# A change to a kernel

A Trainium2 kernel in Tile. Each change is traced through the code before it is run; then its result is given, and at the end why.

## The inputs

From the reference program:

~~~python
D_MODEL = 2048
BATCH = 1
SEQ = 256
DEPTH = 2
EPS = 1e-6
D_A = D_MODEL // 2
CONV_WIDTH = 31
D_B = D_MODEL // 2
CHUNK = 128
HEAD_DIM_B = 128
N_HEADS_B = D_B // HEAD_DIM_B
D_IN_AB = 2 * D_A + 2 * D_B
POOL_WINDOWS = (2, 4, 8, 16)
N_POOL_GROUPS = len(POOL_WINDOWS)
D_POOL_GROUP = D_MODEL // N_POOL_GROUPS
D_FF = -(-8 * D_MODEL // (3 * 256)) * 256
N_MOD = 6
N_EVEN = (DEPTH + 1) // 2
N_ODD = DEPTH // 2
kernel_name = "hybrid_conv_gmlp_pool_adaln_trunk"
_first_inputs = setup_inputs
_narrow_inputs = setup_inputs
~~~

The reference program's inputs, by name, type and shape:

~~~text
x: float32 [1, 256, 2048]
c: float32 [1, 2048]
ada_w: float32 [2, 2048, 12288]
ada_b: float32 [2, 12288]
norm_mix_g: float32 [2, 2048]
norm_ffn_g: float32 [2, 2048]
ab_w_in: float32 [1, 2048, 4096]
a_conv_w: float32 [1, 31, 1024]
a_conv_b: float32 [1, 1024]
a_norm_g: float32 [1, 1024]
a_norm_b: float32 [1, 1024]
b_norm_g: float32 [1, 1024]
b_norm_b: float32 [1, 1024]
b_w_s: float32 [1, 8, 128, 128]
b_bias: float32 [1, 8, 128]
ab_w_out: float32 [1, 2048, 2048]
pool_w: float32 [1, 4, 512, 512]
pool_scale: float32 [1, 2048]
ffn_w1: float32 [2, 2048, 5632]
ffn_w3: float32 [2, 2048, 5632]
ffn_w2: float32 [2, 5632, 2048]
final_g: float32 [2048]
~~~

## The kernel

This version passes the check below. Parts that the changes do not touch are left out, as marked.

~~~python
from contextlib import ExitStack
import concourse.bass as bass
import concourse.tile as tile
from concourse import mybir
from concourse.masks import make_identity
from concourse._compat import with_exitstack
F32 = mybir.dt.float32
F32R = mybir.dt.float32r
AF = mybir.ActivationFunctionType
ALU = mybir.AluOpType
PSUM = bass.MemoryType.PSUM
P = 128
D = 2048
KT = D // P
T = 256
NB = T // P
DFF = 5632
DH = D // 2
HT = DH // P
CW = 31
PADA = CW - 1
PADC = 16
EPS = 1e-6
RAW, HL = 12, 4
RATES = 1.28, 0.71, 0.5, 1.0, 1.0
PE2 = False
PE3 = True
FILL = 5
SOON = 100
WINDOWS = (2, 4, 8, 16)
SH1, SC1, G1, SH2, SC2, G2 = range(6)
class Trunk:
    def __init__(self, ctx, tc, ins, out):
        self.ctx, self.tc, self.nc = ctx, tc, tc.nc
        self.i, self.out = ins, out
        self.bg = []
        self.credit = 0.0
        self.late = []
        self.fill = []
        def pool(name, bufs, **kw):
            return ctx.enter_context(tc.tile_pool(name=name, bufs=bufs, **kw))
        self.cpool = pool("const", 1)
        self.xpool = pool("resid", 1)
        self.apool = pool("act", 1)
        self.rawp = pool("raw", RAW)
        self.hip = pool("whi", HL)
        self.lop = pool("wlo", HL)
        self.accp = pool("acc", 1)
        self.gp = pool("gate", 2)
        self.wk = pool("work", 2)
        self.mmp = pool("mmp", 4, space=PSUM)
        self.tpp = pool("tpp", 2, space=PSUM)
        self.adap = pool("adap", 1, space=PSUM)
        self.msp = pool("msp", 1, space=PSUM)
    def consts(self):
        nc, c = self.nc, self.cpool
        i = self.i
        cs = self.wk.tile([KT, P], F32, name="cs", tag="t", bufs=3)
        nc.sync.dma_start(out=cs, in_=i["c"].rearrange("a (k p) -> (a k) p", p=P))
        warm = c.tile([P, 1], F32, name="warm")
        nc.vector.memset(warm, 0.0)
        nc.scalar.activation(warm, warm, AF.Silu)
        self.ident = c.tile([P, P], F32, name="ident")
        make_identity(nc, self.ident)
        self.identr = c.tile([P, P], F32R, name="identr")
        nc.vector.tensor_copy(self.identr, self.ident)
        self.ones = c.tile([P, P], F32, name="ones")
        nc.vector.memset(self.ones, 1.0)
        self.mhalf = c.tile([P, 1], F32, name="mhalf")
        nc.gpsimd.memset(self.mhalf, -0.5)
        self.pick = c.tile([P, 1], F32, name="pick")
        nc.gpsimd.memset(self.pick, 0.0)
        for j in range(4):
            nc.gpsimd.memset(self.pick[32 * j : 32 * j + 1, :], 1.0)
        ps = self.msp.tile([P, 512], F32, name="ps_c", tag="ms")
        nc.tensor.transpose(ps[:, :KT], cs, self.ident[:KT, :KT])
        self.cond = c.tile([P, KT], F32, name="cond")
        nc.scalar.activation(self.cond, ps[:, :KT], AF.Silu)
        stage = self.wk.tile([P, P], F32, name="stage", tag="t", bufs=3)
        nc.vector.memset(stage, 0.0)
        rows = {}
        r = 0
        def put(name, ap, n):
            nonlocal r
            nc.scalar.dma_start(out=stage[r : r + n, :], in_=ap)
            rows[name] = r
            r += n
        put("mix_g", i["norm_mix_g"].rearrange("l (k p) -> (l k) p", p=P), 2 * KT)
        put("ffn_g", i["norm_ffn_g"].rearrange("l (k p) -> (l k) p", p=P), 2 * KT)
        put("conv_b", i["a_conv_b"].rearrange("l (k p) -> (l k) p", p=P), HT)
        put("a_g", i["a_norm_g"].rearrange("l (k p) -> (l k) p", p=P), HT)
        put("a_b", i["a_norm_b"].rearrange("l (k p) -> (l k) p", p=P), HT)
        put("b_bias", i["b_bias"].rearrange("l h t -> (l h) t"), HT)
        ps = self.msp.tile([P, 512], F32, name="ps_c", tag="ms")
        nc.tensor.transpose(ps[:, :P], stage, self.ident)
        cols = c.tile([P, P], F32, name="cols")
        nc.vector.tensor_copy(cols, ps[:, :P])
        self.col = lambda name, k: cols[:, rows[name] + k : rows[name] + k + 1]
        self.cols = lambda name, k, n: cols[:, rows[name] + k : rows[name] + k + n]
        self.adab = c.tile([P, 2, 6 * KT], F32, name="adab")
        for l in range(2):
            st = self.wk.tile([P, P], F32, name="st_b", tag="t", bufs=3)
            nc.scalar.dma_start(out=st[: 6 * KT, :], in_=i["ada_b"][l].rearrange("(k p) -> k p", p=P))
            ps = self.msp.tile([P, 512], F32, name="ps_b", tag="ms")
            nc.tensor.transpose(ps[:, : 6 * KT], st[: 6 * KT, :], self.ident[: 6 * KT, : 6 * KT])
            nc.vector.tensor_copy(self.adab[:, l, :], ps[:, : 6 * KT])
    def bands(self, tiles):
        nc = self.nc
        self.band = {}
        for w, t in zip(WINDOWS, tiles):
            nc.gpsimd.memset(t[:, :3, :], 1.0 / w)
            for n in range(w - 1):
                nc.gpsimd.memset(t[:, 0, n : n + 1], 1.0 / (n + 1))
            for part, off in ((0, 0), (1, P), (2, 0)):
                nc.gpsimd.affine_select(
                    out=t[:, part, :], in_=t[:, part, :], compare_op=ALU.is_ge, fill=0.0,
                    base=w - 1 - off, pattern=[[-1, P]], channel_multiplier=1,
                )
                if part != 1:
                    nc.gpsimd.affine_select(
                        out=t[:, part, :], in_=t[:, part, :], compare_op=ALU.is_ge, fill=0.0,
                        base=0, pattern=[[1, P]], channel_multiplier=-1,
                    )
                    nc.gpsimd.tensor_tensor(t[:, part, :], t[:, part, :], self.ident, op=ALU.subtract)
            self.band[w] = t
            ps = self.msp.tile([P, P], F32, name="ps_bs", tag="ms")
            nc.tensor.matmul(ps, self.ones, t[:, 0, :], start=True, stop=True)
            nc.vector.tensor_copy(t[:, 3, :], ps)
    def load_rows(self, src):
        t = self.wk.tile([P, 512], F32, name="brow", tag="brow", bufs=1)
        self.nc.gpsimd.memset(t, 0.0)
        n = src.shape[0] // 512
        self.nc.sync.dma_start(out=t[0 : 32 * n : 32, :], in_=src.rearrange("(j n) -> j n", n=512))
        return t
    def split(self, raw):
        nc = self.nc
        hi = self.hip.tile([P, 2, 512], F32R, name="hi", tag="hi")
        lo = self.lop.tile([P, 2, 512], F32R, name="lo", tag="lo")
        nc.scalar.copy(hi, raw)
        nc.vector.tensor_tensor(lo, raw, hi.bitcast(F32), op=ALU.subtract)
        for _ in range(FILL):
            self.filler()
        return hi, lo
    def filler(self):
        while self.fill:
            try:
                next(self.fill[0])
                return
            except StopIteration:
                self.fill.pop(0)
    def load(self, w, row0, col0):
        raw = self.rawp.tile([P, 2, 512], F32, name="raw", tag="raw")
        self.nc.sync.dma_start(
            out=raw,
            in_=w[row0 : row0 + 256, col0 : col0 + 512].rearrange("(k p) n -> p k n", p=P),
        )
        return raw
    def load_wide(self, w, row0, col0):
        raw = self.rawp.tile([P, 2, 512], F32, name="raw", tag="raw")
        wide = raw.rearrange("p a n -> p (a n)")
        self.nc.sync.dma_start(out=wide, in_=w[row0 : row0 + P, col0 : col0 + DH])
        return raw, wide
    def unit(self, w, row0, col0, act, ps, first, last, mid=None):
        raws = [self.load(w, row0 + 256 * h, col0) for h in range(2)]
        for h in range(2):
            if h == 1 and mid is not None:
                mid()
            hi, lo = self.split(raws[h])
            for b in range(NB):
                self.products(hi, lo, h, act, b, ps, first)
            for b in range(NB):
                self.products_lo(hi, lo, h, act, b, ps, last)
        self.after_unit()
    def products(self, hi, lo, h, act, b, ps, first):
        nc = self.nc
        for k in range(2):
            kk = 2 * h + k
            nc.tensor.matmul(ps[b], act[b][0][:, kk, :], hi[:, k, :], start=first and kk == 0, stop=False)
            nc.tensor.matmul(ps[b], act[b][1][:, kk, :], hi[:, k, :], start=False, stop=False)
    def products_lo(self, hi, lo, h, act, b, ps, last):
        for k in range(2):
            kk = 2 * h + k
            self.nc.tensor.matmul(
                ps[b], act[b][0][:, kk, :], lo[:, k, :], start=False, stop=last and kk == 3
            )
    def block(self, cells, hooks={}):
        parts = []
# ... lines 188 to 198 left out
        for _ in cells:
            self.after_unit()
    def cells(self, w, rows, col0, acts, ps):
        n = len(rows)
        return [(w, r, col0, a, ps, u == 0, u == n - 1) for u, (r, a) in enumerate(zip(rows, acts))]
    def chain(self, cells):
        for c in cells:
            self.unit(*c)
    def tail(self, cells, resid, entry):
        self.block(
            cells,
            {
                (1, 0): [lambda: self.soon(resid, 0), lambda: self.soon(entry.start, 0)],
                (1, 2 * len(cells) - 1): [lambda: self.soon(entry.prep, 0, 0)],
            },
        )
        self.soon(resid, 1)
        self.soon(entry.start, 1)
    def soon(self, f, *args):
        with self.tc.high_priority(SOON):
            f(*args)
    def after_unit(self):
        late, self.late = self.late, []
        for f in late:
            f()
        self.tick()
    def banks(self):
        return [self.mmp.tile([P, 512], F32, name=f"mm{b}", tag="mm") for b in range(NB)]
    def tick(self):
        self.credit += self.rate
        while self.credit >= 1.0 and self.bg:
            self.credit -= 1.0
            self.step()
        if not self.bg:
            self.credit = 0.0
    def step(self):
        try:
            next(self.bg[0])
        except StopIteration:
            self.bg.pop(0)
            if self.bg:
                self.step()
    def finish(self, gens):
        while any(g in self.bg for g in gens):
            self.step()
        self.credit = 0.0
    def add(self, *gens):
        self.bg.extend(gens)
        return gens
    def mod(self, l, v, on_pe, then):
        nc = self.nc
        w = self.i["ada_w"][l]
        if on_pe:
            ps = self.adap.tile([P, 512], F32, name="ps_ada", tag="ada")
# ... lines 253 to 261 left out
        else:
            ps = None
            for hh in range(2):
                acc = self.accp.tile([P, DH], F32, name="acc", tag="acc")
                for _ in self.weighed(acc, l, v * D + DH * hh):
                    yield
                if ps is None:
                    ps = self.adap.tile([P, 512], F32, name="ps_ada", tag="ada")
                for j in range(2):
                    o = 32 * (2 * hh + j)
                    nc.tensor.matmul(
                        ps[o : o + 32, :], self.ones[:, :32], acc[:, 512 * j : 512 * j + 512],
                        start=True, stop=True, skip_group_check=True,
                    )
                if hh == 0:
                    yield
        rows = self.wk.tile([P, 512], F32, name="rows", tag="rows", bufs=1)
        nc.vector.tensor_tensor(
            rows, ps, self.load_rows(self.i["ada_b"][l, v * D : (v + 1) * D]), op=ALU.add
        )
        then(rows)
        yield
    def weighed(self, acc, l, col0):
        nc = self.nc
        for u in range(KT // 2):
            for k in (2 * u, 2 * u + 1):
                raw = self.load_wide(self.i["ada_w"][l], k * P, col0)[1]
                if k == 0:
                    nc.vector.tensor_scalar(acc, raw, self.cond[:, 0:1], None, op0=ALU.mult)
                else:
                    nc.vector.scalar_tensor_tensor(
                        acc, raw, self.cond[:, k : k + 1], acc, op0=ALU.mult, op1=ALU.add
                    )
            if u < KT // 2 - 1:
                yield
    def mod_full(self, l, v, dst, gname=None, halves=(0, 1)):
        for hh in halves:
            acc = self.accp.tile([P, DH], F32, name="acc", tag="acc")
            for _ in self.weighed(acc, l, v * D + DH * hh):
                yield
            self.put_cols([(acc, self.ones[:, :1])], HT, l, v, HT * hh, dst, gname)
            yield
    def mod_cols(self, l, v, q, on_pe, dst, gname=None):
        nc = self.nc
        if on_pe:
            acc = self.adap.tile([P, 512], F32, name="ps_ada", tag="ada")
        else:
            acc = self.accp.tile([P, 512], F32, name="accq", tag="acc")
        for u in range(4):
            raws = [self.load(self.i["ada_w"][l], 512 * u + 256 * h, v * D + 512 * q) for h in range(2)]
            for j in range(4):
                k = 4 * u + j
                if on_pe:
                    nc.tensor.matmul(
                        acc[32 * j : 32 * j + 32, :], self.cond[:, k : k + 1].to_broadcast([P, 32]), raws[j // 2][:, j % 2, :],
                        start=u == 0, stop=u == 3, skip_group_check=True,
                    )
                elif k == 0:
                    nc.vector.tensor_scalar(acc, raws[j // 2][:, j % 2, :], self.cond[:, 0:1], None, op0=ALU.mult)
                else:
                    nc.vector.scalar_tensor_tensor(
                        acc, raws[j // 2][:, j % 2, :], self.cond[:, k : k + 1], acc, op0=ALU.mult, op1=ALU.add
                    )
            if u < 3:
                yield
        if on_pe:
            rows = self.wk.tile([P, 512], F32, name="rows", tag="rows", bufs=1)
            nc.scalar.copy(rows, acc)
            parts = [(rows, self.pick)]
        else:
            parts = [(acc, self.ones[:, :1])]
        yield
        self.put_cols(parts, 4, l, v, 4 * q, dst, gname)
        yield
    def put_cols(self, parts, n, l, v, k0, dst, gname):
        nc = self.nc
        ps = self.msp.tile([P, 512], F32, name="ps_col", tag="ms")
        for a in range(n):
            for u, (src, one) in enumerate(parts):
                nc.tensor.matmul(
                    ps[:, a : a + 1], src[:, P * a : P * a + P], one,
                    start=u == 0, stop=u == len(parts) - 1,
                )
        bias = self.adab[:, l, v * KT + k0 : v * KT + k0 + n]
        if gname is None:
            nc.vector.tensor_tensor(dst[:, k0 : k0 + n], ps[:, :n], bias, op=ALU.add)
        else:
            t = self.wk.tile([P, KT], F32, name="sc", tag="sc")
            nc.vector.tensor_tensor(t[:, :n], ps[:, :n], bias, op=ALU.add)
            nc.vector.scalar_tensor_tensor(
                dst[:, k0 : k0 + n], t[:, :n], 1.0, self.cols(gname, l * KT + k0, n),
                op0=ALU.add, op1=ALU.mult,
            )
    def to_bcast(self, rows, dst, n=4):
        nc = self.nc
        hi = self.wk.tile([P, 512], F32R, name="rhi", tag="t", bufs=3)
        lo = self.wk.tile([P, 512], F32R, name="rlo", tag="t", bufs=3)
        self.split_act(rows, hi, lo)
        for j in range(n):
            ps = self.msp.tile([P, 512], F32, name="ps_bc", tag="ms")
            one = self.identr[:, 32 * j : 32 * j + 1].to_broadcast([P, P])
            nc.tensor.matmul(ps, one, hi, start=True, stop=False)
            nc.tensor.matmul(ps, one, lo, start=False, stop=True)
            nc.scalar.copy(dst[:, 512 * j : 512 * j + 512], ps)
    def norm_cols(self, e, l, sc, sh, gname):
        e.parts = [
            self.add(self.mod_cols(l, sc, q, True, e.gs, gname), self.mod_cols(l, sh, q, q == 0, e.sh))
            for q in range(4)
        ]
    def bcast(self, l, v, on_pe, dst, times=None):
        def then(rows):
            if times is not None:
                self.nc.vector.tensor_tensor(rows, rows, self.load_rows(times), op=ALU.mult)
            self.to_bcast(rows, dst)
        return self.mod(l, v, on_pe, then)
    def sumsq(self, b, q):
        if q == 0:
            self.ss[b] = self.wk.tile([P, 4], F32, name="ss", tag=f"ss{b}")
        junk = self.wk.tile([P, 512], mybir.dt.bfloat16, name="junk", tag="junk", bufs=1)
        self.nc.scalar.activation(
            junk, self.x[b][:, 512 * q : 512 * q + 512], AF.Square, accum_out=self.ss[b][:, q : q + 1]
        )
    def rstd(self, b):
        nc = self.nc
        s = self.wk.tile([P, 1], F32, name="s", tag=f"s{b}")
        nc.vector.tensor_reduce(s, self.ss[b], axis=mybir.AxisListType.X, op=ALU.add)
        m = self.wk.tile([P, 1], F32, name="m", tag=f"m{b}")
        nc.vector.tensor_scalar(m, s, 1.0 / D, EPS, op0=ALU.mult, op1=ALU.add)
        r = self.wk.tile([P, 1], F32, name="r", tag=f"r{b}")
        nc.gpsimd.tensor_tensor(r, m, self.mhalf, op=ALU.pow)
        return r
    def transposed(self, b, q, r):
        nc = self.nc
        xr = self.wk.tile([P, 512], F32, name="xr", tag="t", bufs=3)
        nc.vector.tensor_scalar(xr, self.x[b][:, 512 * q : 512 * q + 512], r, None, op0=ALU.mult)
        ps = self.tpp.tile([P, 4, P], F32, name="tp", tag="tp")
        for a in range(4):
            nc.tensor.transpose(ps[:, a, :], xr[:, P * a : P * a + P], self.ident)
        return ps
    def act_tiles(self, b, q):
        hi = self.apool.tile([P, 4, P], F32R, name=f"ah{b}{q}")
        lo = self.apool.tile([P, 4, P], F32R, name=f"al{b}{q}")
        return hi, lo
    def split_act(self, src, hi, lo):
        self.nc.scalar.copy(hi, src)
        self.nc.vector.tensor_tensor(lo, src, hi.bitcast(F32), op=ALU.subtract)
    def scaled(self, src, q, b, gs, sh):
        nc = self.nc
        h = self.wk.tile([P, 4, P], F32, name="h32", tag="h32")
        for a in (0, 2, 1, 3):
            k = 4 * q + a
            g, t = gs[:, k : k + 1], sh[:, k : k + 1]
            if a < 2:
                nc.scalar.activation(h[:, a, :], src[:, a, :], AF.Identity, scale=g, bias=t)
            else:
                nc.vector.tensor_scalar(h[:, a, :], src[:, a, :], g, t, op0=ALU.mult, op1=ALU.add)
        hi, lo = self.act_tiles(b, q)
        self.split_act(h, hi, lo)
        return hi, lo
    def prep_norm(self, e, b, q):
        e.act[q][b] = self.scaled(self.transposed(b, q, e.r[b]), q, b, e.gs, e.sh)
    def prep_late(self, e, b, q):
        (self.prep_norm if q < 3 else self.prep_plain)(e, b, q)
    def prep_plain(self, e, b, q):
        t = self.apool.tile([P, 4, P], F32, name=f"xT{b}{q}", tag=f"al{b}{q}")
        self.nc.scalar.copy(t, self.transposed(b, q, e.r[b]))
        e.act[q][b] = t
    def advance(self, g, n):
        for _ in range(n if g in self.bg else 0):
            next(g, None)
    def close(self, g):
        if g in self.bg:
            for _ in g:
                pass
            self.bg.remove(g)
    def between(self, gens, slot):
        for g in gens:
            if slot < 4:
                self.advance(g, 1)
            elif slot == 4:
                self.close(g)
    def started(self, e, w_cols, rate, then=None):
        self.rate = 0.0
        ps = [self.banks(), self.banks()]
        ps.append([self.tpp.tile([P, 512], F32, name=f"mt{b}", tag="tp") for b in range(NB)])
        for g in e.parts[0]:
            self.close(g)
        for q in range(4):
            e.act[q] = [self.scaled(e.act[q][b], q, b, e.gs, e.sh) for b in range(NB)]
            nxt = e.parts[q + 1] if q < 3 else ()
            for u, (w, col0) in enumerate(w_cols):
                self.unit(
                    w, 512 * q, col0, e.act[q], ps[u], q == 0, q == 3, lambda: self.between(nxt, 2 * u)
                )
                self.between(nxt, 2 * u + 1)
            if q == 0 and then is not None:
                then()
        self.rate = rate
        return ps
    def begun(self, e, w_cols, rest):
        self.soon(e.prep, 0, 1)
        ps = [self.banks(), self.banks()]
        cells = [[(w, 512 * q, c, None, None, q == 0, q == 3) for q in range(4)] for w, c in w_cols]
        def at(n, q):
            w, row, c, _, _, first, last = cells[n][q]
            return w, row, c, e.act[q], ps[n], first, last
        late = [(1, 0), (1, 1), (0, 2), (1, 2), (0, 3), (1, 3)]
        slots = [(0, 2), (0, 3), (1, 0), (1, 1), (1, 2), (1, 3)]
        self.block(
            [at(0, 0), at(0, 1)], {at: [lambda c=c: self.soon(e.prep, *c)] for at, c in zip(slots, late)}
        )
        self.unit(*at(0, 2))
        self.chain([at(1, q) for q in range(3)])
        ps.append([self.tpp.tile([P, 512], F32, name=f"mt{b}", tag="tp") for b in range(NB)])
        self.chain([at(2, q) for q in range(3)])
        self.finish(rest)
        e.act[3] = [self.scaled(e.act[3][b], 3, b, e.gs, e.sh) for b in range(NB)]
        self.chain([at(n, 3) for n in range(3)])
        return ps
    def to_act(self, src, hi, lo):
        nc = self.nc
        ps = self.tpp.tile([P, 4, P], F32, name="tp", tag="tp")
        for a in range(4):
            nc.tensor.transpose(ps[:, a, :], src[:, P * a : P * a + P], self.ident)
        nc.scalar.copy(hi, ps)
        nc.vector.tensor_tensor(lo, ps, hi.bitcast(F32), op=ALU.subtract)
    def residual(self, ps, g, q, b, squares):
        nc = self.nc
        t = self.wk.tile([P, 512], F32, name="gy", tag="t", bufs=3)
        xs = self.x[b][:, 512 * q : 512 * q + 512]
        nc.vector.tensor_tensor(t, ps, g[:, 512 * q : 512 * q + 512], op=ALU.mult)
        nc.vector.tensor_tensor(xs, xs, t, op=ALU.add)
        if squares:
            self.sumsq(b, q)
    def mixer_ab(self, e, nxt):
        nc, i = self.nc, self.i
        with ExitStack() as s:
            p = s.enter_context(self.tc.tile_pool(name="ab", bufs=1))
            aT = p.tile([P, HT, PADA + T], F32, name="aT")
            nc.gpsimd.memset(aT[:, :, :PADA], 0.0)
            wcT = p.tile([P, HT, P], F32, name="wcT")
            cw = p.tile([P, HT, 32], F32, name="cw")
            bgb = self.gp.tile([P, D], F32, name="bgb", tag="gate")
            bg, bb = bgb[:, :DH], bgb[:, DH:]
            w_in = i["ab_w_in"][0]
            raw = p.tile([P, 4, 512], F32, name="prm", tag="v")
            ws = raw[:, :2, :].rearrange("p a (h s) -> p (a h) s", s=P)
            cwr = raw[:, 2:, :].rearrange("p a n -> p (a n)")
            nrm = p.tile([P, 2, 512], F32, name="nrm", tag="co")
            nc.gpsimd.memset(nrm, 0.0)
            nc.scalar.dma_start(out=ws, in_=i["b_w_s"][0].rearrange("h t s -> t h s"))
            nc.scalar.dma_start(out=cwr[:CW, :], in_=i["a_conv_w"][0])
            for n, name in enumerate(("b_norm_g", "b_norm_b")):
                nc.scalar.dma_start(out=nrm[0:64:32, n, :], in_=i[name][0].rearrange("(j n) -> j n", n=512))
            def params():
                nc.gpsimd.affine_select(
                    out=ws, in_=ws, compare_op=ALU.is_ge, fill=0.0, base=0,
                    pattern=[[0, HT], [-1, P]], channel_multiplier=1,
                )
                for hh in range(2):
                    ps = self.msp.tile([P, 4, P], F32, name="tp", tag="ms")
                    for a in range(4):
                        nc.tensor.transpose(ps[:, a, :], ws[:, 4 * hh + a, :], self.ident)
                    nc.vector.tensor_copy(wcT[:, 4 * hh : 4 * hh + 4, :], ps)
                    ps = self.msp.tile([P, 4, P], F32, name="tp", tag="ms")
                    for a in range(4):
                        k = 4 * hh + a
                        nc.tensor.transpose(ps[:, a, :CW], cwr[:CW, k * P : k * P + P], self.ident[:CW, :CW])
                    nc.vector.tensor_copy(cw[:, 4 * hh : 4 * hh + 4, :CW], ps[:, :, :CW])
                self.to_bcast(nrm[:, 0, :], bg, 2)
                self.to_bcast(nrm[:, 1, :], bb, 2)
            for b in range(NB):
                e.start(b)
                for q in range(4):
                    e.prep(b, q)
            held = self.started(e, [(w_in, 0), (w_in, DH), (w_in, 512)], RATES[0], params)
            act = e.act
            co = p.tile([P, HT, T], F32, name="co", tag="co")
            vv = p.tile([P, NB, DH], F32, name="vv", tag="v")
            v = [vv[:, b, :] for b in range(NB)]
            def proj(col0):
                ps = self.banks()
                self.chain(self.cells(w_in, range(0, D, 512), col0, act, ps))
                return ps
            mixT = [[None] * NB for _ in range(4)]
            done = []
            def conv(k0):
                for t0 in (k0, k0 + 2):
                    for j in range(CW):
                        for k in (t0, t0 + 1):
                            src = aT[:, k, j : j + T]
                            if j == 0:
                                nc.vector.tensor_scalar(
                                    co[:, k, :], src, cw[:, k, 0:1], self.col("conv_b", k),
                                    op0=ALU.mult, op1=ALU.add,
                                )
                            else:
                                nc.vector.scalar_tensor_tensor(
                                    co[:, k, :], src, cw[:, k, j : j + 1], co[:, k, :],
                                    op0=ALU.mult, op1=ALU.add,
                                )
                            yield
            def norm_a():
                ms = self.msp.tile([P, T], F32, name="ps_ln", tag="ms")
                for k in range(HT):
                    nc.tensor.matmul(ms, self.ones, co[:, k, :], start=k == 0, stop=k == HT - 1)
                mean = p.tile([P, T], F32, name="mean")
                nc.scalar.mul(mean, ms, 1.0 / DH)
                yield
                sq = p.tile([P, HT, T], F32, name="sq", tag="v")
# ... lines 572 to 576 left out
                ms = self.msp.tile([P, NB], F32, name="ps_var", tag="ms")
# ... lines 578 to 584 left out
                rv = p.tile([P, NB], F32, name="rv")
# ... lines 586 to 588 left out
                rw = p.tile([P, NB, P], F32, name="rw")
                nc.vector.tensor_copy(rw, rv.unsqueeze(2).to_broadcast([P, NB, P]))
                ms = self.msp.tile([P, T], F32, name="ps_rstd", tag="ms")
# ... lines 592 to 608 left out
            def gated(q, pv, pg):
                for b in range(NB):
                    sg = self.wk.tile([P, 512], F32, name="sg", tag="s1")
                    nc.scalar.activation(sg, pg[b], AF.Sigmoid)
                    at = self.wk.tile([P, 512], F32, name="at", tag="hm")
                    nc.vector.tensor_tensor(at, sg, pv[b], op=ALU.mult)
                    def post(at=at, q=q, b=b):
                        ps = self.msp.tile([P, 4, P], F32, name="tp", tag="ms")
                        for a in range(4):
                            nc.tensor.transpose(ps[:, a, :], at[:, P * a : P * a + P], self.ident)
                        nc.scalar.copy(aT[:, 4 * q : 4 * q + 4, PADA + b * P : PADA + (b + 1) * P], ps)
                    self.late.append(post)
# ... lines 621 to 628 left out
            for b in range(NB):
                st = self.wk.tile([P, 2, nc.vector.BN_STATS_DIM], F32, name="st", tag="st")
                for q in range(2):
                    nc.vector.bn_stats(out=st[:, q, :], in_=v[b][:, 512 * q : 512 * q + 512])
                mv = self.wk.tile([P, nc.vector.BN_AGGR_DIM], F32, name="mv", tag="mv")
                nc.vector.bn_aggr(out=mv, in_=st)
                m = self.wk.tile([P, 1], F32, name="m", tag=f"m{b}")
# ... lines 636 to 640 left out
            def mix(b):
                for hh in range(2):
                    ps = self.tpp.tile([P, 4, P], F32, name="tp", tag="tp")
                    for a in range(4):
                        h = 4 * hh + a
                        nc.tensor.matmul(ps[:, a, :], wcT[:, h, :], v[b][:, h * P : h * P + P], start=True, stop=True)
                    for a in range(4):
                        h = 4 * hh + a
                        nc.scalar.activation(
                            v[b][:, h * P : h * P + P], ps[:, a, :], AF.Identity, bias=self.col("b_bias", h)
                        )
            self.late.append(lambda: [mix(b) for b in range(NB)])
            for q in range(2):
                pu = proj(D + 512 * q)
                for b in range(NB):
                    bo = self.wk.tile([P, 512], F32, name="bo", tag="hm")
# ... lines 657 to 666 left out
                    def resid(b):
                        self.residual(ps[b], self.g1, n, b, half == 0)
# ... lines 669 to 679 left out
    def mix_tiles(self, b, q):
        hi = self.apool.tile([P, 4, P], F32R, name=f"mh{b}{q}", tag=f"ah{b}{q}")
        lo = self.apool.tile([P, 4, P], F32R, name=f"ml{b}{q}", tag=f"al{b}{q}")
        return hi, lo
    def prep_pool(self, e, b, g):
        nc = self.nc
        gs, sh = e.gs, e.sh
        band = self.band[WINDOWS[g]]
        if b == 0:
            e.sums = self.wk.tile([P, 4], F32, name="sums", tag="sums")
# ... lines 690 to 692 left out
        t = self.wk.tile([P, 512], F32, name="xc", tag=("s1", "hm")[b])
        nc.vector.tensor_scalar(t, self.x[b][:, 512 * g : 512 * g + 512], e.r[b], None, op0=ALU.mult)
        e.xc[b] = t
        ps = self.tpp.tile([P, 4, P], F32, name="tp", tag="tp")
# ... lines 697 to 702 left out
        pl = self.wk.tile([P, 4, P], F32, name="h32", tag="h32")
# ... lines 704 to 714 left out
        hi, lo = self.mix_tiles(b, g)
        self.split_act(pl, hi, lo)
        e.act[g][b] = (hi, lo)
    def mixer_c(self, e, nxt):
        for g in range(4):
            ps = self.banks()
            cells = self.cells(self.i["pool_w"][0, g], (0,), 0, (e.act[g],), ps)
            def resid(b):
                self.residual(ps[b], self.g1, g, b, True)
# ... lines 724 to 732 left out
    def ffn(self, p, l, e, nxt, gen_g2, rest):
# ... lines 734 to 737 left out
        held = {}
# ... lines 739 to 750 left out
        def up(which, n):
            if (which, n) in held:
                return held.pop((which, n))
            ps = self.banks()
            cells = self.cells(w1 if which == 1 else w3, range(0, D, 512), 512 * n, act, ps)
            self.chain(cells)
            return ps
        posts = []
        for gi, grp in enumerate(groups):
            hid = []
            for ci, n in enumerate(grp):
# ... lines 762 to 766 left out
                for b in range(NB):
                    t = self.wk.tile([P, 512], F32, name="s1", tag="s1")
# ... lines 769 to 772 left out
                for b in range(NB):
                    hm = self.wk.tile([P, 512], F32, name="hm", tag="hm")
                    nc.vector.tensor_tensor(hm, s1[b], p3[b], op=ALU.mult)
                    hi = p.tile([P, 4, P], F32R, name=f"hh{b}{ci}", tag=f"hh{b}{ci}")
                    lo = p.tile([P, 4, P], F32R, name=f"hl{b}{ci}", tag=f"hl{b}{ci}")
# ... lines 778 to 784 left out
            elif gi == 2 and l == 0:
                spare = "hh03", "hh13", "hl03", "hl13"
                self.bands([p.tile([P, 4, P], F32, name=f"band{t}", tag=t) for t in spare])
            for n in range(4):
                ps = self.banks()
                last = gi == len(groups) - 1
                cells = self.cells(w2, [512 * m for m in grp], 512 * n, hid, ps)
                def resid(b):
                    self.residual(ps[b], self.g2, n, b, last)
                if last and n == 3:
                    self.chain(cells[:-2])
                    self.tail(cells[-2:], resid, nxt)
                    break
                self.chain(cells)
                for b in range(NB):
                    resid(b)
                    if last and l == 1:
                        xs = self.x[b][:, 512 * n : 512 * n + 512]
                        nc.vector.tensor_tensor(xs, xs, self.fg[:, 512 * n : 512 * n + 512], op=ALU.mult)
    def finish_out(self, b, r):
        nc = self.nc
        x, fg = self.x[b], self.fg
        nc.vector.scalar_tensor_tensor(x[:, 1536:], x[:, 1536:], r, fg[:, 1536:], op0=ALU.mult, op1=ALU.mult)
        nc.scalar.activation(x[:, :DH], x[:, :DH], AF.Copy, scale=r)
        nc.vector.tensor_scalar(x[:, DH:1536], x[:, DH:1536], r, None, op0=ALU.mult)
        for q, eng in ((1, nc.sync), (0, nc.scalar)):
            sl = slice(DH * q, DH * q + DH)
            eng.dma_start(out=self.out[0, b * P : (b + 1) * P, sl], in_=x[:, sl])
    def gate(self):
        return self.gp.tile([P, D], F32, name="gate", tag="gate")
    def run(self):
        nc, i = self.nc, self.i
        self.ss = [None] * NB
        self.consts()
        self.x = []
        for b in range(NB):
            xb = self.xpool.tile([P, D], F32, name=f"x{b}")
            nc.sync.dma_start(out=xb, in_=i["x"][0, b * P : (b + 1) * P, :])
            self.x.append(xb)
            for q in range(4):
                self.sumsq(b, q)
        def cols(name):
            return self.cpool.tile([P, KT], F32, name=name)
        mix0 = Entry(self, self.prep_plain, cols("gs01"), cols("sh00"))
        ffn0 = Entry(self, self.prep_plain, cols("gs04"), cols("sh03"))
        mix1 = Entry(self, self.prep_pool, cols("gs11"), cols("sh10"))
        ffn1 = Entry(self, self.prep_late, cols("gs14"), cols("sh13"))
        last = Entry(self, None, None, None)
        self.norm_cols(mix0, 0, SC1, SH1, "mix_g")
        self.finish(mix0.parts[0][:1])
        self.g1 = self.gate()
        self.gen_g1 = self.add(self.bcast(0, G1, True, self.g1))
        scale = [self.mod_cols(0, SC2, q, True, ffn0.gs, "ffn_g") for q in range(4)]
        shift = [self.mod_cols(0, SH2, q, False, ffn0.sh) for q in range(4)]
        self.add(*scale, *shift)
        ffn0.parts = list(zip(scale, shift))
        self.mixer_ab(mix0, ffn0)
        self.g2 = self.gate()
        g2 = self.add(self.bcast(0, G2, False, self.g2))
        with ExitStack() as s:
            p = s.enter_context(self.tc.tile_pool(name="ffn", bufs=1))
            self.g1 = self.gate()
            more = self.add(
                self.mod_full(1, SC1, mix1.gs, "mix_g"), self.mod_full(1, SH1, mix1.sh),
                self.bcast(1, G1, False, self.g1, times=i["pool_scale"][0]),
                self.mod_full(1, SC2, ffn1.gs, "ffn_g", (0,)), self.mod_full(1, SH2, ffn1.sh, None, (0,)),
                self.mod_cols(1, SC2, 2, PE2, ffn1.gs, "ffn_g"), self.mod_cols(1, SH2, 2, PE2, ffn1.sh),
            )
            self.ffn(p, 0, ffn0, mix1, g2, None)
            self.finish(more)
            self.rate = RATES[3]
            rest = self.add(
                self.mod_cols(1, SC2, 3, PE3, ffn1.gs, "ffn_g"), self.mod_cols(1, SH2, 3, PE3, ffn1.sh)
            )
            self.mixer_c(mix1, ffn1)
            self.rate = RATES[4]
            self.g2 = self.gate()
            g2 = self.add(self.bcast(1, G2, False, self.g2))
            self.fg = self.gate()
            nc.sync.dma_start(out=self.fg, in_=i["final_g"].partition_broadcast(P))
            self.ffn(p, 1, ffn1, last, g2, rest)
class Entry:
    def __init__(self, t, prep, gs, sh):
        self.t, self.how, self.gs, self.sh = t, prep, gs, sh
        self.r, self.xc = [None] * NB, [None] * NB
        self.act = [[None] * NB for _ in range(4)]
        self.parts = []
    def start(self, b):
        self.r[b] = self.t.rstd(b)
        if self.how is None:
            self.t.finish_out(b, self.r[b])
    def prep(self, b, q):
        if self.how is not None:
            self.how(self, b, q)
@with_exitstack
def trunk_kernel(ctx: ExitStack, tc: tile.TileContext, ins, out):
    Trunk(ctx, tc, ins, out).run()
_INS = [
# ... lines 883 to 886 left out
def kernel(**inputs):
# ... lines 888 to 893 left out
    arrays, ins = {}, {}
    for name in _INS:
        a = _np.ascontiguousarray(inputs[name])
        arrays[f"in_{name}_dram"] = a
        ins[name] = nc.dram_tensor(
            f"in_{name}_dram", a.shape, _mybir.dt.from_np(a.dtype), kind="ExternalInput"
        ).ap()
    out = nc.dram_tensor("out_0_dram", (1, T, D), F32, kind="ExternalOutput").ap()
# ... lines 902 to 906 left out
~~~

## The check

Each version is built for the chip and then run in the instruction-level simulator with its race detector on. The run must end, and the outputs must be finite and agree with the reference within bounds. A version can fail by a data race, a semaphore race, a deadlock, NaN or inf, wrong values, a read of memory that it has not written, or a refusal by the build. The simulator fills memory that was never written with NaN and refuses most reads of bytes that still belong to an earlier tile. Tile gives a tile its slot at its first write; tiles of one tag take their slots in the order in which the code first writes them, while other ready work may be reordered; a deadlock over slots is found when the kernel is built. The race detector takes semaphore waits and drains, with what follows from them, as order. Queue order serves between TensorE's matmuls and transposes, except in the row-tile case below; on another engine it does not order a compute instruction's write after an earlier compute instruction's read, whatever the distance. It also counts as data races, when nothing orders them, two engines on one PSUM bank and 32-partition quadrant, reads included; two matmuls from different row tiles of one tiling mode into one bank and quadrant; and two Pool instructions in which different Q7 cores both read or both write the same 16 partitions, the cores being counted from each operand's start partition. A wait on an engine's compute instruction covers its earlier compute instructions. Most reads of SBUF or PSUM bytes last written under another tensor's name are refused, padding included.

## Change 1, to the kernel above

~~~diff
--- before.py
+++ after.py
@@ -1,4 +1,4 @@
-from contextlib import ExitStack
+from contextlib import ExitStack, contextmanager
 import concourse.bass as bass
 import concourse.tile as tile
 from concourse import mybir
@@ -9,6 +9,9 @@
 AF = mybir.ActivationFunctionType
 ALU = mybir.AluOpType
 PSUM = bass.MemoryType.PSUM
+ENG = mybir.EngineType
+ORDERED = (ENG.PE, ENG.DVE, ENG.Activation, ENG.SP)
+AFTER = mybir.DependencyInfo(mybir.DependencyClass.NoSync, mybir.DependencyReason.DATA)
 P = 128
 D = 2048
 KT = D // P
@@ -55,8 +58,6 @@
     def consts(self):
         nc, c = self.nc, self.cpool
         i = self.i
-        cs = self.wk.tile([KT, P], F32, name="cs", tag="t", bufs=3)
-        nc.sync.dma_start(out=cs, in_=i["c"].rearrange("a (k p) -> (a k) p", p=P))
         warm = c.tile([P, 1], F32, name="warm")
         nc.vector.memset(warm, 0.0)
         nc.scalar.activation(warm, warm, AF.Silu)
@@ -72,38 +73,66 @@
         nc.gpsimd.memset(self.pick, 0.0)
         for j in range(4):
             nc.gpsimd.memset(self.pick[32 * j : 32 * j + 1, :], 1.0)
+    def opening(self, e):
+        nc, c, i = self.nc, self.cpool, self.i
+        sc, sh = e.parts[0]
+        cs = self.wk.tile([KT, P], F32, name="cs", tag="t", bufs=3)
+        nc.sync.dma_start(out=cs, in_=i["c"].rearrange("a (k p) -> (a k) p", p=P))
         ps = self.msp.tile([P, 512], F32, name="ps_c", tag="ms")
         nc.tensor.transpose(ps[:, :KT], cs, self.ident[:KT, :KT])
         self.cond = c.tile([P, KT], F32, name="cond")
         nc.scalar.activation(self.cond, ps[:, :KT], AF.Silu)
-        stage = self.wk.tile([P, P], F32, name="stage", tag="t", bufs=3)
-        nc.vector.memset(stage, 0.0)
+        def tokens(b):
+            nc.sync.dma_start(out=self.x[b], in_=i["x"][0, b * P : (b + 1) * P, :])
+            for q in range(4):
+                self.sumsq(b, q)
+        def entry(b):
+            e.start(b)
+            for q in range(4):
+                e.prep(b, q)
+        stage = c.tile([P, P], F32, name="stage")
+        nc.gpsimd.memset(stage, 0.0)
         rows = {}
         r = 0
         def put(name, ap, n):
             nonlocal r
-            nc.scalar.dma_start(out=stage[r : r + n, :], in_=ap)
+            nc.sync.dma_start(out=stage[r : r + n, :], in_=ap)
             rows[name] = r
             r += n
+        next(sc)
+        next(sc)
+        tokens(0)
+        next(sc)
         put("mix_g", i["norm_mix_g"].rearrange("l (k p) -> (l k) p", p=P), 2 * KT)
+        tokens(1)
+        entry(0)
+        next(sc)
         put("ffn_g", i["norm_ffn_g"].rearrange("l (k p) -> (l k) p", p=P), 2 * KT)
+        st = [self.wk.tile([P, P], F32, name=f"st_b{l}", tag="t", bufs=3) for l in range(2)]
+        for l in range(2):
+            nc.sync.dma_start(out=st[l][: 6 * KT, :], in_=i["ada_b"][l].rearrange("(k p) -> k p", p=P))
+        next(sh)
         put("conv_b", i["a_conv_b"].rearrange("l (k p) -> (l k) p", p=P), HT)
         put("a_g", i["a_norm_g"].rearrange("l (k p) -> (l k) p", p=P), HT)
         put("a_b", i["a_norm_b"].rearrange("l (k p) -> (l k) p", p=P), HT)
         put("b_bias", i["b_bias"].rearrange("l h t -> (l h) t"), HT)
+        next(sh)
+        self.adab = c.tile([P, 2, 6 * KT], F32, name="adab")
+        for l in range(2):
+            ps = self.msp.tile([P, 512], F32, name="ps_b", tag="ms")
+            nc.tensor.transpose(ps[:, : 6 * KT], st[l][: 6 * KT, :], self.ident[: 6 * KT, : 6 * KT])
+            nc.vector.tensor_copy(self.adab[:, l, :], ps[:, : 6 * KT])
+        entry(1)
         ps = self.msp.tile([P, 512], F32, name="ps_c", tag="ms")
         nc.tensor.transpose(ps[:, :P], stage, self.ident)
         cols = c.tile([P, P], F32, name="cols")
         nc.vector.tensor_copy(cols, ps[:, :P])
         self.col = lambda name, k: cols[:, rows[name] + k : rows[name] + k + 1]
         self.cols = lambda name, k, n: cols[:, rows[name] + k : rows[name] + k + n]
-        self.adab = c.tile([P, 2, 6 * KT], F32, name="adab")
-        for l in range(2):
-            st = self.wk.tile([P, P], F32, name="st_b", tag="t", bufs=3)
-            nc.scalar.dma_start(out=st[: 6 * KT, :], in_=i["ada_b"][l].rearrange("(k p) -> k p", p=P))
-            ps = self.msp.tile([P, 512], F32, name="ps_b", tag="ms")
-            nc.tensor.transpose(ps[:, : 6 * KT], st[: 6 * KT, :], self.ident[: 6 * KT, : 6 * KT])
-            nc.vector.tensor_copy(self.adab[:, l, :], ps[:, : 6 * KT])
+        self.close(sc)
+        next(sh)
+        next(sh)
+        self.close(sh)
     def bands(self, tiles):
         nc = self.nc
         self.band = {}
@@ -301,7 +330,7 @@
                 yield
             self.put_cols([(acc, self.ones[:, :1])], HT, l, v, HT * hh, dst, gname)
             yield
-    def mod_cols(self, l, v, q, on_pe, dst, gname=None):
+    def mod_cols(self, l, v, q, on_pe, dst, gname=None, staged=False):
         nc = self.nc
         if on_pe:
             acc = self.adap.tile([P, 512], F32, name="ps_ada", tag="ada")
@@ -322,7 +351,7 @@
                     nc.vector.scalar_tensor_tensor(
                         acc, raws[j // 2][:, j % 2, :], self.cond[:, k : k + 1], acc, op0=ALU.mult, op1=ALU.add
                     )
-            if u < 3:
+            if u < 3 or staged:
                 yield
         if on_pe:
             rows = self.wk.tile([P, 512], F32, name="rows", tag="rows", bufs=1)
@@ -330,7 +359,8 @@
             parts = [(rows, self.pick)]
         else:
             parts = [(acc, self.ones[:, :1])]
-        yield
+        if not staged:
+            yield
         self.put_cols(parts, 4, l, v, 4 * q, dst, gname)
         yield
     def put_cols(self, parts, n, l, v, k0, dst, gname):
@@ -365,7 +395,10 @@
             nc.scalar.copy(dst[:, 512 * j : 512 * j + 512], ps)
     def norm_cols(self, e, l, sc, sh, gname):
         e.parts = [
-            self.add(self.mod_cols(l, sc, q, True, e.gs, gname), self.mod_cols(l, sh, q, q == 0, e.sh))
+            self.add(
+                self.mod_cols(l, sc, q, True, e.gs, gname, staged=q > 0),
+                self.mod_cols(l, sh, q, q == 0, e.sh, staged=q > 0),
+            )
             for q in range(4)
         ]
     def bcast(self, l, v, on_pe, dst, times=None):
@@ -440,7 +473,18 @@
                 self.advance(g, 1)
             elif slot == 4:
                 self.close(g)
-    def started(self, e, w_cols, rate, then=None):
+    @contextmanager
+    def in_order(self):
+        traced = self.nc.cur_bb.bb.instructions
+        n = len(traced)
+        yield
+        before = {}
+        for ins in traced[n:]:
+            if ins.engine in ORDERED:
+                if ins.engine in before:
+                    self.tc.add_manual_dep(ins, before[ins.engine].name, AFTER, reason="in_order")
+                before[ins.engine] = ins
+    def started(self, e, w_cols, rate, then={}):
         self.rate = 0.0
         ps = [self.banks(), self.banks()]
         ps.append([self.tpp.tile([P, 512], F32, name=f"mt{b}", tag="tp") for b in range(NB)])
@@ -450,12 +494,17 @@
             e.act[q] = [self.scaled(e.act[q][b], q, b, e.gs, e.sh) for b in range(NB)]
             nxt = e.parts[q + 1] if q < 3 else ()
             for u, (w, col0) in enumerate(w_cols):
-                self.unit(
-                    w, 512 * q, col0, e.act[q], ps[u], q == 0, q == 3, lambda: self.between(nxt, 2 * u)
-                )
-                self.between(nxt, 2 * u + 1)
-            if q == 0 and then is not None:
-                then()
+                raws = [self.load(w, 512 * q + 256 * h, col0) for h in range(2)]
+                cuts = [self.split(raw) for raw in raws]
+                for h, (hi, lo) in enumerate(cuts):
+                    for b in range(NB):
+                        self.products(hi, lo, h, e.act[q], b, ps[u], q == 0)
+                    for b in range(NB):
+                        self.products_lo(hi, lo, h, e.act[q], b, ps[u], q == 3)
+                    self.between(nxt, 2 * u + h)
+                self.after_unit()
+            if q in then:
+                then[q]()
         self.rate = rate
         return ps
     def begun(self, e, w_cols, rest):
@@ -509,10 +558,11 @@
             cwr = raw[:, 2:, :].rearrange("p a n -> p (a n)")
             nrm = p.tile([P, 2, 512], F32, name="nrm", tag="co")
             nc.gpsimd.memset(nrm, 0.0)
-            nc.scalar.dma_start(out=ws, in_=i["b_w_s"][0].rearrange("h t s -> t h s"))
-            nc.scalar.dma_start(out=cwr[:CW, :], in_=i["a_conv_w"][0])
-            for n, name in enumerate(("b_norm_g", "b_norm_b")):
-                nc.scalar.dma_start(out=nrm[0:64:32, n, :], in_=i[name][0].rearrange("(j n) -> j n", n=512))
+            def tables():
+                nc.sync.dma_start(out=ws, in_=i["b_w_s"][0].rearrange("h t s -> t h s"))
+                nc.sync.dma_start(out=cwr[:CW, :], in_=i["a_conv_w"][0])
+                for n, name in enumerate(("b_norm_g", "b_norm_b")):
+                    nc.sync.dma_start(out=nrm[0:64:32, n, :], in_=i[name][0].rearrange("(j n) -> j n", n=512))
             def params():
                 nc.gpsimd.affine_select(
                     out=ws, in_=ws, compare_op=ALU.is_ge, fill=0.0, base=0,
@@ -530,11 +580,11 @@
                     nc.vector.tensor_copy(cw[:, 4 * hh : 4 * hh + 4, :CW], ps[:, :, :CW])
                 self.to_bcast(nrm[:, 0, :], bg, 2)
                 self.to_bcast(nrm[:, 1, :], bb, 2)
-            for b in range(NB):
-                e.start(b)
-                for q in range(4):
-                    e.prep(b, q)
-            held = self.started(e, [(w_in, 0), (w_in, DH), (w_in, 512)], RATES[0], params)
+            with self.in_order():
+                self.opening(e)
+                held = self.started(
+                    e, [(w_in, 0), (w_in, DH), (w_in, 512)], RATES[0], {0: tables, 1: params}
+                )
             act = e.act
             co = p.tile([P, HT, T], F32, name="co", tag="co")
             vv = p.tile([P, NB, DH], F32, name="vv", tag="v")
@@ -816,13 +866,7 @@
         nc, i = self.nc, self.i
         self.ss = [None] * NB
         self.consts()
-        self.x = []
-        for b in range(NB):
-            xb = self.xpool.tile([P, D], F32, name=f"x{b}")
-            nc.sync.dma_start(out=xb, in_=i["x"][0, b * P : (b + 1) * P, :])
-            self.x.append(xb)
-            for q in range(4):
-                self.sumsq(b, q)
+        self.x = [self.xpool.tile([P, D], F32, name=f"x{b}") for b in range(NB)]
         def cols(name):
             return self.cpool.tile([P, KT], F32, name=name)
         mix0 = Entry(self, self.prep_plain, cols("gs01"), cols("sh00"))
@@ -831,7 +875,6 @@
         ffn1 = Entry(self, self.prep_late, cols("gs14"), cols("sh13"))
         last = Entry(self, None, None, None)
         self.norm_cols(mix0, 0, SC1, SH1, "mix_g")
-        self.finish(mix0.parts[0][:1])
         self.g1 = self.gate()
         self.gen_g1 = self.add(self.bcast(0, G1, True, self.g1))
         scale = [self.mod_cols(0, SC2, q, True, ffn0.gs, "ffn_g") for q in range(4)]
~~~

### Trace

**Step 1. Hunks in order.**
- Imports and constants: `contextmanager`, `ENG`, `ORDERED` (PE, DVE, Activation, SP; no Pool), `AFTER` (NoSync).
- `consts`: loses the load of `cs`. The rest after `pick` moves to `opening(e)`.
- `opening`: touches tag "t" (cs, st_b0, st_b1, xr), tag "ms", tag "ada", "rows", and a new const tile `stage` (512 B). Its memset is on Pool and its DMAs on sync.
- `mod_cols`: `staged` moves one yield.
- `norm_cols`: passes `staged=q > 0`.
- `in_order`: adds edges between consecutive same-engine instructions.
- `started`: both halves are split before the products, `between` gets slots `2*u+h`, and `then` becomes a dict.
- `mixer_ab`: `tables` runs after q=0 and `params` after q=1.
- `run`: x tiles are only declared there, and `finish(mix0.parts[0][:1])` is gone.

**Step 2. Generator counts in `opening`.** For q=0, `staged` is False. `sc` yields after u=0, 1 and 2, then after u=3 plus `nc.scalar.copy(rows, acc)`, then after `put_cols`. Four `next(sc)` calls stop it before `put_cols`. `self.close(sc)` runs `put_cols`, which reads `self.adab` and `self.cols("mix_g")`; both are assigned above that line. `sh` gets two nexts (u=0, 1), two more (u=2, then u=3 with rows), then close. Both are in `self.bg` from `norm_cols`, so `if g in self.bg` is true and the remove is legal. `started` later finds them absent and skips them. No `StopIteration` can escape a bare `next`, since four is below five yields.

**Step 3. Is `cond` written before its first read?** `nc.scalar.activation(self.cond, ...)` precedes the first `next(sc)`. `ident`, `pick` and `ones` stay in `consts`. The x tiles are written by `tokens(b)` before `sumsq`, and `entry(b)` follows its `tokens(b)`. Closed.

**Step 4. `stage`.** The rows are 32+32+8+8+8+8 = 96. Rows 96..127 are zero from the memset of all 128 partitions, so the transpose reads only written bytes. The Pool memset then SP DMA is a write after write on a tile, an order that Tile generates.

**Step 5. Tag "t", 3 slots, now with program order enforced.** Can a first write wait for a reader that is later in its own queue? In `opening` the writes are cs, four xr of `entry(0)`, st_b0, st_b1, then four xr of `entry(1)`. cs is read by its transpose before any xr. Each xr is read by its four transposes at once. st_b0 and st_b1 hold two slots until the `ps_b` transposes, and those stand before `entry(1)`. The old long-lived `stage` would have held a third slot, but it is in const now. All the waits point backwards.

**Step 6. Other tags.** "ada": `sh` writes first after the copy of `sc`'s bank. "rows": `sc`'s rows are read in `close(sc)`, and `sh` writes rows only at its fourth next, after that. "ms" in `opening`: ps_c, ps_b, ps_b, ps_c, ps_col, ps_col, each evacuated in the statement after it is filled. "tp": eight prep tiles, each copied by `nc.scalar.copy(t, ...)`, then two `mt` tiles kept through q=3; `scaled` and `params` use no "tp". "al": xT is read into h32 before `lo` takes its slot. No forward wait is found.

**Step 7. `started` by hand.** At q=0, u=0 it loads two raws and makes two hi and two lo (4 slots each), so the next unit fits as well. Products for h=0 start with `first and kk == 0`; h=1 has kk=2, 3; stop falls at q=3, kk=3 of h=1. The accumulation terms are those of `unit`. Slots 0..3 advance each staged generator through u=0..3. Slot 4 closes it: copy (for `sc`), `put_cols`, end. `sh` for q≥1 keeps `accq` in one "acc" slot until its close, before the next q starts. At q=3 `nxt` is empty. `gs`/`sh` columns 4(q+1).. are thus written before the next `scaled`. The largest raw use is six per slot, below 12. `rate` is 0, so `after_unit` steps nothing.

**Step 8. Tables.** `ws`, `cwr` and `nrm` are DMAed after q=0 and read in `params` after q=1. `nrm` was memset before. `prm` gets its first write there, ahead of `vv` and `sq` in tag "v". `wcT`, `cw`, `bg` and `bb` are used only after `started`. In "gate", `bgb` and `g1` take the two slots, and `g1`'s generator cannot run under rate 0. Closed.

**Step 9. `in_order`.** `add_manual_dep(ins, before[...].name, ...)` runs from the later instruction to the earlier one, the direction of an issue-after edge. Every edge follows trace order, as the data edges do, so they make no cycle. The edges are NoSync and add no wait; the data dependencies still have to produce their own. A consecutive DVE pair, such as the two scalings of `acc`, has both edge kinds. Whether one record could displace the other is builder behaviour that no printed line decides. The Trainium skill's VectorE page says that a same-engine read after write needs a semaphore, so this stays a small risk.

**Step 10. Engine rules.** All DMAs moved to sync are plain fp32 copies into SBUF. The new memset is Pool on SBUF. PSUM writers and readers are PE, ACT and DVE as before, and each tile has its own bank. The `ada` matmuls use different column quadrants from one row tile. No bank conflict is added.

**Step 11. Space, as `stage` adds 512 B.** Small tiles are rounded to 32 B.
- const: warm, mhalf and pick 96; ident, identr, ones, cols and stage 2560; cond 64; adab 768; eight column tiles 512. Total 4000.
- resid 16384, act 32768, raw 49152, hi and lo 32768, acc 4096, gate 16384.
- work: t 6144, brow 2048, rows 2048, junk 1024, h32, s1 and hm 12288, small tags about 832. Total 24384.

The sum is 179936. The "ab" pool: aT 9152, wcT 4096, cw 1024, v 8192, co 8192, mean 1024, rv 32, rw 1024, so 32736. Total 212672. The ffn pool, if it has four `hh`/`hl` pairs per b, is 32768, total 212704. The Trainium skill's SBUF page gives about 208 KiB usable, about 212,800 B. The room is roughly 100 to 200 B before small tiles in omitted lines. It fits on the printed lines, narrowly.

**Step 12. Correction to step 6 on PSUM count.** mmp 4, tpp 2, adap 1 and msp 1 make 8 banks, unchanged.

**Step 13. Weighing.** No certain fault was found. The riskiest new access is `put_cols` of `sc`, reading `adab` and `cols` that are now built mid-generator; `self.close(sc)` after both assignments closes it. The narrow SBUF margin (a refusal) comes first among the remaining risks, then the handling of NoSync edges beside data edges. The forecast is a pass.

Verdict before the run: it passes the check (chance of passing: 80 in 100).

### Result

The version passed the check. It also gave the right result on a Trainium2 chip.

## Why change 1 passed

A near version deadlocked:

~~~text
DeadlockException: Deadlock detected!
Tile brow_5019 (needed by I-5020, InstMemset from kernel.py::160) is waiting for a slot of tag 'brow' (without tag= or offset=, a tile's tag is its name) of pool 'work' (bufs=1); all of that tag's slots are held by brow_1992.
Tile ps_ada_245 (needed by I-250, InstMatmult from kernel.py::344) is waiting for a slot of tag 'ada' of pool 'adap' (bufs=1); all of that tag's slots are held by ps_ada_144.
[cut]
~~~

From that version to this one:

~~~diff
--- before.py
+++ after.py
@@ -397,6 +397,6 @@
         e.parts = [
             self.add(
-                self.mod_cols(l, sc, q, True, e.gs, gname, staged=True),
-                self.mod_cols(l, sh, q, q == 0, e.sh, staged=True),
+                self.mod_cols(l, sc, q, True, e.gs, gname, staged=q > 0),
+                self.mod_cols(l, sh, q, q == 0, e.sh, staged=q > 0),
             )
             for q in range(4)
~~~

PSUM tag "ada" has one slot, and in `opening` both `sc` and `sh` of q=0 use it. PSUM: `sc`'s bank is freed by `nc.scalar.copy(rows, acc)`, so that copy must not be ordered behind `sh`'s first matmul.

With `staged=q > 0`, q=0 gets False. `if u < 3 or staged:` gives no yield after u=3, so the fourth `next(sc)` runs the last matmuls and the copy, and stops at `if not staged: yield`. The first `next(sh)` comes later.

The near version passed `staged=True`. Its fourth `next(sc)` stopped before the copy, leaving it to `self.close(sc)`, after `next(sh)` and `entry(1)`. The message fits: `ps_ada_245`, needed by a matmul, waits while `ps_ada_144` holds the slot.

The cycle likely closes through `in_order`. The copy is queued on Activation behind `entry(1)`'s copies. These need PE transposes, which are queued behind `sh`'s matmul, which needs the slot. The `brow` line is likely a consequence. The message does not name these edges.

The deciding rule comes from the stated slot behaviour and the code: with one slot, the holder's last reader must not be ordered behind the next tile's first write.

The trace in hindsight. Step 6 decided it: "`sh` writes first after the copy of `sc`'s bank". It rests on step 2's yield count, and both recount correctly. No step's conclusion is false. Step 12's label is off: step 6 gives no PSUM count to correct, and the count of 8 banks is right.

Step 9 argues only that trace-order edges make no cycle among themselves. The near version shows that such edges can deadlock together with a slot wait, which steps 5 and 6 cover for this version. Step 13 ranks the `adab` and `cols` reads as riskiest and passes over the "ada" handover.

Step 11's sums recount to 212672 and 212704, but the ffn pool is a stated guess on left-out lines. The result settles that the build found space, and that the NoSync edges left the needed data waits in place for this run.

To carry over. When interleaved generators share a one-slot tag and their queues are pinned to trace order, count each `next` and check that the step which reads the held tile out is traced before the other generator's first write.
